# A change to a kernel

A Trainium2 kernel in Tile. Each change is traced through the code before it is run; then its result is given, and at the end why.

## The inputs

From the reference program:

~~~python
D_MODEL = 1024
BATCH = 1
SEQ = 256
DEPTH = 1
MIX_WIDTH = D_MODEL
RET_HEADS = 4
RET_DK = MIX_WIDTH // (2 * RET_HEADS)
RET_DV = MIX_WIDTH // (2 * RET_HEADS)
RET_WIDTH = RET_HEADS * RET_DV
RET_CHUNK = 128
DIFF_HEADS = 4
DIFF_DQK = MIX_WIDTH // (4 * DIFF_HEADS)
DIFF_DV = 2 * DIFF_DQK
DIFF_WIDTH = DIFF_HEADS * DIFF_DV
Q_BLOCK = 128
IN_SPLITS = [RET_HEADS * RET_DK, RET_HEADS * RET_DK, RET_WIDTH, RET_WIDTH,
             DIFF_HEADS * 2 * DIFF_DQK, DIFF_HEADS * 2 * DIFF_DQK, DIFF_WIDTH]
IN_COLS = sum(IN_SPLITS)
IN_OFFSETS = [int(o) for o in np.cumsum(IN_SPLITS)[:-1]]
PEER_HEADS = 8
PEER_TOPK = 16
N_KEYS = 128
N_EXPERTS = N_KEYS * N_KEYS
PEER_DQ = 256
PEER_TOKEN_BLOCK = 128
RMS_EPS = 1e-6
NEG_INF = -1e30
CHUNK = 64
EPS = 1e-6
A_HEADS = 8
A_DK = 128
A_DV = 128
A_QK = A_HEADS * A_DK
A_V = A_HEADS * A_DV
CONV_W = 4
CONV_CH = 2 * A_QK + A_V
B_HEADS = 8
B_DK = 128
B_DV = 128
B_K = B_HEADS * B_DK
B_V = B_HEADS * B_DV
P_HEADS = 8
P_DKEY = 256
def setup_inputs(seed=0):
    out = dict(first_inputs(seed))
    for name, value in second_inputs(seed + 1).items():
        if name != "x":
            out[name + "_2"] = value
    return out
def setup_inputs(seed=0):
    import zlib
    import numpy as np
    out = dict(_drawn_inputs(seed))
    spreads = {}
    factors = {'diff_lambda': 3.109,
     'a_onorm_2': 35.802,
     'b_lower_bound_2': 5.116,
     'b_onorm_2': 41.431,
     'final_norm_2': 22.877,
     'norm2_2': 13.837}
    for name, (base, spread) in spreads.items():
        noise = np.random.default_rng([zlib.crc32(name.encode()), seed]).standard_normal(out[name].shape)
        drawn = base * np.exp(spread * noise) if base else spread * noise
        out[name] = jnp.asarray(drawn.astype(out[name].dtype))
    for name, factor in factors.items():
        out[name] = (out[name] * factor).astype(out[name].dtype)
    return out
~~~

## The kernel

This version passes the check below. Parts that the changes do not touch are left out, as marked.

~~~python
from collections import deque
from contextlib import ExitStack, nullcontext
import numpy as np
import concourse.bass as bass
import concourse.tile as tile
from concourse import mybir
F32 = mybir.dt.float32
FR = mybir.dt.float32r
BF16 = mybir.dt.bfloat16
F16 = mybir.dt.float16
U32 = mybir.dt.uint32
I32 = mybir.dt.int32
ACTF = mybir.ActivationFunctionType
ALU = mybir.AluOpType
AX = mybir.AxisListType
PSUM = bass.MemoryType.PSUM
P = 128
T = 256
D = 1024
NC = 8
EPS = 1e-6
RAW, HI, LO = 3, 3, 3
SPLIT = 64
RET_H = 4
CONST_COLS = {}
def _constants():
# ... lines 27 to 46 left out
        lh.append(np.concatenate([mt, mt], axis=1))
# ... lines 48 to 60 left out
    al = np.zeros((P, 4, 384))
# ... lines 62 to 67 left out
    return np.ascontiguousarray(np.concatenate(cols, axis=1))
CONSTS = _constants()
class K:
    def __init__(self, tc, ins, ctx, plan):
        self.tc, self.nc, self.i = tc, tc.nc, ins
        self.fix = ctx.enter_context(tc.tile_pool(name="fix", bufs=1))
        self.ring = ctx.enter_context(tc.tile_pool(name="ring", bufs=1))
        self.ps = ctx.enter_context(tc.tile_pool(name="ps", bufs=1, space=PSUM))
        self.xh = self.fix.tile([P, NC, T], FR, name="xh")
        self.xl = self.fix.tile([P, NC, T], FR, name="xl")
        self.x = self.fix.tile([P, 2, D], F32, name="x")
        for tt in range(2):
            self.nc.sync.dma_start(out=self.x[:, tt, :], in_=ins["x"][tt])
        self.ident = self.const(self.fix, "ident")
        self.mhalf = self.fix.tile([P, 16], F32, name="mhalf")
        self.nc.vector.memset(self.mhalf, -0.5)
        self.plan = plan
        self.n_dma = self.n_cv = self.n_use = 0
# ... lines 86 to 91 stand in the diff
    def const(self, pool, name, late=False):
        a, b = CONST_COLS[name]
# ... lines 94 to 102 left out
    def bank(self, shape, dt=F32):
        tag = self.free.popleft()
        self.uid += 1
        t = self.ps.tile(shape, dt, tag=tag, name=f"b{tag}")
        return tag, t
# ... lines 108 to 112 left out
    def need(self, n):
        while len(self.free) < n:
            yield
    def done(self, tag):
        self.free.append(tag)
    def spread(self, out, name):
        self.fetch(out, self.i[name].to_broadcast([P, D]), True)
        return out
    def _dma(self):
        n = self.n_dma
        r = self.ring.tile([P, D], F32, tag="raw", name="raw", bufs=RAW)
        self.last_raw = self.nc.sync.dma_start(out=r, in_=self.plan[n]).ins
        self.raw[n] = r
        self.n_dma += 1
# ... lines 127 to 135 stand in the diff
                eng.tensor_tensor(out=l[:, a:b], in0=r[:, a:b], in1=h[:, a:b].bitcast(F32), op=ALU.subtract)
        self.hl[n] = (h, l)
        self.n_cv += 1
    def prefetch(self, ahead=2):
        end = len(self.plan)
        while self.n_cv < min(end, self.n_use + ahead):
            while self.n_dma < min(end, self.n_cv + RAW):
                self._dma()
# ... lines 144 to 149 stand in the diff
            self.prefetch(1)
        self.n_use += 1
        return self.hl.pop(n)
    def tile_ch(self, xh=None, xl=None, tag=None):
        xh, xl = (self.xh, self.xl) if xh is None else (xh, xl)
        h, l = self.weights()
        h = h.rearrange("p (c n) -> p c n", c=NC)
# ... lines 157 to 161 left out
        for c in range(NC):
            xc, yc = (xh[c], xl[c]) if isinstance(xh, list) else (xh[:, c, :], xl[:, c, :])
            for k, (a, b) in enumerate(((h, xc), (h, yc), (l, xc))):
# ... lines 165 to 170 stand in the diff
    def step(self, budget=1.5):
        self.spent -= budget
        while self.bg and self.spent < 0:
            try:
                self.spent += next(self.bg[0]) or 0.0
# ... lines 176 to 210 left out
        while not all(t in self.free for t in tags):
# ... lines 212 to 220 left out
    def acc_tile(self, tt, w, a, first, last, halves=(0, 1)):
        (h, l), (ah, al) = w, a
        ts = slice(tt * P, (tt + 1) * P)
# ... lines 224 to 238 left out
    def square(self, src, junk, acc):
        self.nc.scalar.activation(out=junk, in_=src, func=ACTF.Square, scale=D ** -0.5, accum_out=acc)
    def diagonal(self, out, r):
        self.nc.vector.tensor_scalar(out=out, in0=self.ident, scalar1=r, scalar2=None, op0=ALU.mult)
# ... lines 243 to 245 left out
    def rsqrt(self, out, m):
        return self.nc.gpsimd.tensor_tensor(out=out, in0=m, in1=self.mhalf[:, 0:1], op=ALU.pow)
    def columns(self):
        s = self.fix.tile([P, 8], F32, name="nrm", tag="nrm", bufs=2)
        return [s[:, n:n + 1] for n in range(8)]
    def transposed(self, tt, x, dr):
        nc = self.nc
# ... lines 253 to 292 stand in the diff
        x, s = self.x[:, tt, :], self.columns()
        for dh in range(2):
            hs = self.half(dh)
            self.add_half(tt, dh, None)
            self.square(x[:, hs], xn[:, hs], s[dh])
        for dh in range(2):
            hs = self.half(dh)
            nc.vector.tensor_tensor(out=xg[:, hs], in0=x[:, hs], in1=gn[:, hs], op=ALU.mult)
        nc.vector.tensor_scalar(out=s[4], in0=s[0], scalar1=s[1], scalar2=EPS, op0=ALU.add, op1=ALU.add)
        self.rsqrt(s[6], s[4])
        self.diagonal(xn[:, 0:P], s[6])
        self.transposed(tt, xg, xn[:, 0:P])
    def norm_twice(self, tt, scale, gb, gbn, xg, xgn, xn):
# ... lines 306 to 319 left out
        last = self.rsqrt(s[7], s[5])
# ... lines 321 to 330 left out
    def final(self, tt, scale, gb, xg, xn, out):
        nc = self.nc
        x, s = self.x[:, tt, :], self.columns()
        for dh in range(2):
            hs = self.half(dh)
            self.add_half(tt, dh, scale)
            self.square(x[:, hs], xn[:, hs], s[dh])
        for dh in range(2):
            hs = self.half(dh)
            nc.vector.tensor_tensor(out=xg[:, hs], in0=x[:, hs], in1=gb[:, hs], op=ALU.mult)
        nc.vector.tensor_scalar(out=s[4], in0=s[0], scalar1=s[1], scalar2=EPS, op0=ALU.add, op1=ALU.add)
        self.rsqrt(s[6], s[4])
        self.scaled(xn, xg, s[6])
        for dh in range(2):
            hs = self.half(dh)
            nc.sync.dma_start(out=out[tt][:, hs], in_=xn[:, hs])
BUD = [1.6, 1.6]
CUT = [0, 1024, 640]
# ... lines 349 to 355 stand in the diff
GS = 2.0 ** 15
def topk16(k, values, v16, i16):
# ... lines 358 to 363 left out
class Peer:
    def __init__(self, k, b, *gs):
        self.k, self.b, self.gs = k, b, gs
    def retrieve(self, tk, sc, st, it):
# ... lines 368 to 372 left out
        for tt in range(2):
# ... lines 374 to 400 left out
        for tt in range(2):
# ... lines 402 to 416 left out
            ts = slice(tt * P, (tt + 1) * P)
# ... lines 418 to 429 left out
    def gates(self):
        k, nc = self.k, self.k.nc
        pend = deque()
        for t0 in range(0, T, NB * OT):
            o1, *ow = [self.oh.tile([P, NB, P, OT], F16, name=n, tag=n, bufs=2) for n in ("o1", "ow0", "ow1")]
# ... lines 435 to 446 left out
            while len(pend) > NB * OT // TB or (pend and t0 + NB * OT >= T):
# ... lines 448 to 453 left out
                ts = slice(t1, t1 + TB)
# ... lines 455 to 473 left out
    def run(self, after):
        k, nc = self.k, self.k.nc
        b = self.b
        with ExitStack() as es:
# ... lines 478 to 486 left out
            tks = k.tc.tile_pool(name=f"tk{b}", bufs=1)
            tk = tks.__enter__()
            self.a0 = ap0.tile([P, SPLIT, T], F32, name="a0")
            nc.vector.tensor_copy(out=self.iota, in_=k.const(tk, "iota").unsqueeze(2).to_broadcast([P, P, OT]))
            skT = tk.tile([P, 16, P], F32, name="skT")
# ... lines 492 to 500 stand in the diff
                    nc.tensor.matmul(out=s[:, tt, :], lhsT=q[:, tt * P:(tt + 1) * P], rhs=skT[:, hp, :], start=True, stop=True)
                yield 0.0
                sc = tk.tile([P, 2, P], F32, name="sc", bufs=3)
                nc.scalar.activation(out=sc, in_=s, func=ACTF.Copy)
                k.done(tag)
                yield 0.0
                for tt in range(2):
                    topk16(k, sc[:, tt, :], st[:, tt, hp], it[:, tt, hp])
# ... lines 509 to 518 stand in the diff
                        k.bg.remove(gen)
                k.step(1.0)
                k.prefetch()
            k.lo_cut = CUT[1]
            k.spawn(self.retrieve(tk, None, st, it))
            closed = False
            order = list(range(SPLIT, P)) + list(range(SPLIT))
            parts = deque()
# ... lines 527 to 534 stand in the diff
                    parts.append((h, l))
                return h, l
            for e in range(P):
# ... lines 538 to 544 stand in the diff
                    k.drain()
                    act_parts(0)
                self.gelu(e, k.tile_ch())
                k.step(BUD[0])
# ... lines 549 to 560 stand in the diff
                if n == P - LAST - 4:
                    for m in range(LAST):
                        last.append(act_parts(P - LAST + m))
                a, w = parts.popleft(), k.weights()
# ... lines 565 to 580 stand in the diff
        if next(g, "end") == "end":
            k.bg.remove(g)
def transposed(k, pool, src, name, tag, bufs=1, out=None):
    yield from k.need(1)
    bt, ps = k.bank([P, 2, P])
    for tt in range(2):
        k.nc.tensor.transpose(out=ps[:, tt, :], in_=src[:, tt * P:(tt + 1) * P], identity=k.ident)
    yield
    v = out if out is not None else pool.tile([P, 2, P], F32, name=name, tag=tag, bufs=bufs)
# ... lines 590 to 598 stand in the diff
            wait()
        w, a = k.weights(), (ch[:, c, :], cl[:, c, :])
        if n < len(order) - last:
# ... lines 602 to 612 stand in the diff
    nc = k.nc
# ... lines 614 to 625 stand in the diff
        cl = pool.tile([P, 8, T], FR, name="cl")
        sg = pool.tile([P, 4, T], F32, name="sg")
        ready = set()
        def finish(c, bt, o):
# ... lines 630 to 635 left out
            on = pool.tile([P, 2, P], F32, name="on", tag="on", bufs=2)
# ... lines 637 to 645 left out
            if c < 4:
                y = pool.tile([P, T], F32, name="fy", tag="fy", bufs=2)
                nc.vector.tensor_tensor(out=y, in0=v, in1=sg[:, c, :], op=ALU.mult)
                nc.scalar.activation(out=ch[:, c, :], in_=y, func=ACTF.Copy)
                nc.vector.tensor_tensor(out=cl[:, c, :], in0=y, in1=ch[:, c, :].bitcast(F32), op=ALU.subtract)
            else:
                nc.scalar.activation(out=ch[:, c, :], in_=v, func=ACTF.Copy, scale=sub)
                nc.vector.scalar_tensor_tensor(out=cl[:, c, :], in0=v, scalar=sub, in1=ch[:, c, :].bitcast(F32),
# ... lines 654 to 661 stand in the diff
            for p in range(2):
                nc.tensor.matmul(out=s0[:, p, :], lhsT=q[:, p, 0:P], rhs=kk[:, 0:P], start=True, stop=True)
                nc.tensor.matmul(out=s1[:, p, :], lhsT=q[:, p, P:T], rhs=kk, start=True, stop=True)
# ... lines 665 to 677 left out
            for i, sc in enumerate((sc0, sc1)):
                for p in range(2):
                    nc.scalar.activation(out=sc[:, p, :], in_=sc[:, p, :], func=ACTF.Exp, bias=mx[:, 2 * i + p:2 * i + p + 1],
                                         accum_out=sm[:, i, p:p + 1])
# ... lines 682 to 694 left out
            at = pool.tile([P, 3, P], F32, name="at", tag="at", bufs=2)
# ... lines 696 to 732 left out
        for h in range(4):
            ps = k.tile_ch()
            s = pool.tile([P, T], F32, name="sig", tag="sig", bufs=2)
            sig = nc.scalar.activation(out=s, in_=ps, func=ACTF.Sigmoid).ins
            nc.vector.tensor_tensor(out=sg[:, h, :], in0=ps, in1=s, op=ALU.mult)
# ... lines 738 to 764 stand in the diff
                    if kind + n == "dq" and h == 2:
                        ret = k.const(pool, "ret", True).rearrange("p (h n) -> p h n", h=4)
                    if kind + n == "rq" and h == 0:
# ... lines 768 to 779 stand in the diff
def mix2(k):
    nc = k.nc
    with k.tc.tile_pool(name="m2", bufs=1) as pool:
        Mix2(k, pool).run()
class Mix2:
    def __init__(self, k, pool):
        self.k, self.pool, self.pin = k, pool, None
    def t(self, shape, name, dt=F32, tag=None, bufs=1):
        tag = tag or name
        return self.pool.tile(shape, dt, name=name, tag=tag, bufs=BUFS.get(tag, bufs))
# ... lines 790 to 792 left out
    def columns(self):
        k, nc, pool = self.k, self.k.nc, self.pool
        wr = k.w_ba
        wh = self.t([P, NC, 16], "bah", FR)
        wl = self.t([P, NC, 16], "bal", FR)
# ... lines 798 to 800 left out
        bt, ps = k.bank([16, T])
# ... lines 802 to 809 left out
        bt, ps = k.bank([P, 2, 16])
        for tt in range(2):
# ... lines 812 to 836 left out
        for _ in range(4):
# ... lines 838 to 846 left out
        bt, ps = k.bank([P, 3, H])
        for tt in range(2):
            nc.tensor.matmul(out=ps[:, tt, :], lhsT=self.triu, rhs=g[:, tt, :], start=True, stop=True)
        nc.tensor.matmul(out=ps[:, 2, :], lhsT=self.ones, rhs=g[:, 0, :], start=True, stop=True)
        gc = self.t([P, 2, H], "gc")
# ... lines 852 to 880 left out
        ps, done = k.tile_wide()
# ... lines 882 to 898 left out
        bt, ps = k.bank([P, 2, P])
        for tt in range(2):
# ... lines 901 to 911 left out
    def delta(self, g4):
# ... lines 913 to 935 left out
        dec = self.dec[g4]
        decc = self.t([P, 2, 4, P], "decc", tag="decc")
        for tt in range(2):
            nc.gpsimd.tensor_tensor(out=decc[:, tt], in0=dec[:, tt], in1=bc(ck[:, tt]), op=ALU.mult)
            nc.gpsimd.tensor_tensor(out=dec[:, tt], in0=dec[:, tt], in1=bc(rk[:, tt]), op=ALU.mult)
        for tt in range(2):
            nc.gpsimd.tensor_tensor(out=self.vs[:, tt, hsl], in0=self.vs[:, tt, hsl], in1=bc(irk[:, tt]), op=ALU.mult)
        nc.gpsimd.tensor_tensor(out=self.kt[:, 0, hsl], in0=self.kt[:, 0, hsl], in1=bc(kdr), op=ALU.mult)
# ... lines 944 to 956 stand in the diff
        X = self.t([P, 2, 4, P], "X")
        yield from self.blocks16(lt, X)
# ... lines 959 to 961 left out
        for lev in range(4, 7):
# ... lines 963 to 966 left out
            px = [k.bank([R, 4, P]) for tt in range(2)]
# ... lines 968 to 985 left out
            bt, ps = k.bank([P, 8, 64])
# ... lines 987 to 989 left out
            f = X.rearrange("p t h (b two s) -> p (t h b) two s", two=2, s=s)[:, :, 0, :]
            nc.vector.tensor_tensor(out=f, in0=f, in1=ps.rearrange("p h (b s) -> p (h b) s", s=s), op=ALU.subtract)
# ... lines 992 to 1003 stand in the diff
        u = self.t([P, 4, P], "u", tag="pm")
        yield from k.need(2)
        bt, ps = k.bank([P, 4, P])
        for n, h in enumerate(hs):
            nc.tensor.matmul(out=ps[:, n, :], lhsT=XT[:, 0, n, :], rhs=self.vs[:, 0, h, :], start=True, stop=True)
        bw, pw = k.bank([P, 4, P])
# ... lines 1010 to 1019 left out
        bt, ps = k.bank([P, 4, P])
# ... lines 1021 to 1029 left out
        o0, o1 = lt[:, 0], lt[:, 1]
# ... lines 1031 to 1034 left out
        bt, ps = k.bank([P, 4, P])
# ... lines 1036 to 1049 left out
        bt, ps = k.bank([P, 4, P])
# ... lines 1051 to 1056 left out
        for tt, o in enumerate((o0, o1)):
# ... lines 1058 to 1065 left out
        nc.vector.tensor_tensor(out=fq, in0=rq, in1=f.rearrange("p (a b) -> p a b", a=2), op=ALU.mult)
        for tt, o in enumerate((o0, o1)):
# ... lines 1068 to 1086 stand in the diff
        l8 = lt.rearrange("p t h n -> p (t h) n")
        x8 = X.rearrange("p t h n -> p (t h) n")
        S = self.t([P, 32, 32], "svS", tag="XT")
        nc.gpsimd.memset(S, 0.0)
        nc.gpsimd.memset(X, 0.0)
# ... lines 1092 to 1100 left out
        for b in range(2):
            bs = slice(16 * b, 16 * b + 16)
# ... lines 1103 to 1113 left out
        for b in range(2):
            bs = slice(16 * b, 16 * b + 16)
# ... lines 1116 to 1126 left out
    def hgrn(self, h):
# ... lines 1128 to 1131 left out
        kk = self.t([P, T], "hk", bufs=2)
# ... lines 1133 to 1139 left out
        bt, ps = k.bank([P, 2, P])
        for tt in range(2):
            ts = slice(tt * P, (tt + 1) * P)
# ... lines 1143 to 1147 left out
        last = lambda n: b[:, 64 * n + 63:64 * n + 64]
# ... lines 1149 to 1151 left out
        for n, (sc, bias) in enumerate(((-1.0, s01), (-1.0, last(1)), (1.0, None), (1.0, last(2)))):
            cs = slice(64 * n, 64 * n + 64)
# ... lines 1154 to 1159 left out
        bt, ps = k.bank([P, P])
# ... lines 1161 to 1165 left out
        for lev in range(6, -1, -1):
# ... lines 1167 to 1170 left out
            if lev == 6:
                for n in range(4):
                    cs = slice(64 * n, 64 * n + 64)
# ... lines 1174 to 1210 left out
        bt, o = k.bank([P, 2, P])
# ... lines 1212 to 1218 left out
        for tt in range(2):
# ... lines 1220 to 1222 left out
        on = self.t([P, 2, P], "hon", bufs=2)
# ... lines 1224 to 1228 left out
        bt, ps = k.bank([P, 2, P])
        for tt in range(2):
# ... lines 1231 to 1245 left out
        bt, pt = k.bank([P, 2, P])
        for tt in range(2):
# ... lines 1248 to 1252 left out
    def run(self):
        k, nc, pool = self.k, self.k.nc, self.pool
        self.ready = set()
        self.oah, self.oal = self.t([P, H, T], "oah", FR), self.t([P, H, T], "oal", FR)
# ... lines 1257 to 1263 left out
        self.dec = [self.t([P, 2, 4, P], f"dec{n}") for n in range(2)]
# ... lines 1265 to 1270 left out
        self.bi, self.sgb = self.t([P, 2, H, P], "bi"), self.t([P, H, T], "sgb")
        def after(n=1):
            for _ in range(n):
                pass_round(k, 10)
            k.prefetch()
        def silu(ps, out, scale=None):
            s = self.t([P, T], "ss", tag="c1")
            self.sigmoid(s, ps)
            if scale is None:
# ... lines 1280 to 1285 stand in the diff
            if kind == "c":
                self.conv(h, what)
            elif kind == "a":
# ... lines 1289 to 1304 left out
        with k.tc.issue_after(self.last_sigmoid):
            self.lnexp = k.ln_exp()
        for n in range(2):
            k.spawn(self.chain(n))
        for h in range(H):
            ps = k.tile_ch()
# ... lines 1311 to 1317 stand in the diff
        while not all(("delta", n) in self.ready for n in range(2)):
            pass_round(k, 10)
        self.ga, self.gb = ga, gb = self.t([P, H, T], "ga", tag="qc"), self.t([P, H, T], "gb", tag="kc")
        self.ob = [[self.t([P, 4, T], f"ob{a}{b}", FR, tag=t) for b, t in enumerate(tt)] for a, tt in enumerate((("X", "XT"), ("decc", "ob11")))]
        for n in range(2):
            k.spawn(self.out_chain(n))
# ... lines 1324 to 1333 left out
        self.ready.add("ya")
        while k.bg:
            pass_round(k, 10)
        mh, ml = self.t([P, H, T], "mh", FR, tag="kt"), self.t([P, H, T], "ml", FR, tag="fs")
        obh = [self.ob[c // 4][0][:, c % 4, :] for c in range(8)]
        obl = [self.ob[c // 4][1][:, c % 4, :] for c in range(8)]
# ... lines 1340 to 1346 stand in the diff
                nc.vector.tensor_tensor(out=y, in0=ps, in1=gb[:, j, :], op=ALU.mult)
# ... lines 1348 to 1370 stand in the diff
    def chain(self, n):
        for h in range(n, H, 2):
            yield from self.hgrn(h)
    def out_gate(self):
        while not all(("core", h) in self.ready for h in range(H)):
# ... lines 1376 to 1397 left out
def mix2_out_order():
    for j in range(10):
        if j < 8:
            yield "b", j
        if j > 1:
            yield "w", j - 2
# ... lines 1404 to 1410 stand in the diff
    v_order = list(range(SPLIT, P)) + list(range(SPLIT))
    plan = [i["w_in"][n] for n in range(28)] + [i["w_out"][n * P:(n + 1) * P] for n in MIX1_OUT]
    plan += [i["wq1"][n] for n in range(16)] + [i["u1"][n] for n in range(P)] + [i["v1"][:, n, :] for n in v_order]
    plan += [i["w_in_2"][n] for n in range(80)]
    plan += [i["w_branch_a_2"][n] for n in range(8)]
    for step in mix2_out_order():
        plan.append(i["w_branch_b_2"][step[1]] if step[0] == "b" else i["w_out_2"][step[1] * P:(step[1] + 1) * P])
    plan += [i["wq2"][n] for n in range(16)] + [i["u2"][n] for n in range(P)] + [i["v2"][:, n, :] for n in v_order]
    with ExitStack() as es:
        k = K(tc, ins, es, plan)
# ... lines 1421 to 1453 stand in the diff
        "dt_bias_2": c(a["dt_bias_2"].reshape(1, 8)),
        "a_onorm_2": col(a["a_onorm_2"][0]),
        "b_lower_bound_2": c(a["b_lower_bound_2"].reshape(2, 8, P).transpose(2, 0, 1)),
        "b_onorm_2": col(a["b_onorm_2"][0]),
        "w_branch_a_2": _tiles(a["w_branch_a_2"][0]),
# ... lines 1459 to 1465 stand in the diff
        "final_norm_2": c(a["final_norm_2"].reshape(1, D)),
    }
def kernel(**inputs):
    import concourse.bacc as bacc
    from concourse.bass_utils import run_bass_kernel_spmd
    nc = bacc.Bacc("TRN2", target_bir_lowering=False, num_devices=1)
    arrays = {f"in_{n}_dram": v for n, v in _layout(inputs).items()}
    ins = {n[3:-5]: nc.dram_tensor(n, v.shape, mybir.dt.from_np(v.dtype), kind="ExternalInput").ap() for n, v in arrays.items()}
# ... lines 1474 to 1478 left out
~~~

## The check

Each version is built for the chip and then run in the instruction-level simulator with its race detector on. The run must end, and the outputs must be finite and agree with the reference within bounds. A version can fail by a data race, a semaphore race, a deadlock, NaN or inf, wrong values, a read of memory that it has not written, or a refusal by the build. The simulator fills memory that was never written with NaN and refuses most reads of bytes that still belong to an earlier tile. Tile gives a tile its slot at its first write; tiles of one tag take their slots in the order in which the code first writes them, while other ready work may be reordered; a deadlock over slots is found when the kernel is built.

## Change 1, to the kernel above

~~~diff
--- before.py
+++ after.py
@@ -86,6 +86,7 @@
         self.raw, self.hl = {}, {}
         self.free = deque(["y0", "y1", "y2", "y3", "g0", "g1"])
         self.lo_cut = D
+        self.place = {}
         self.uid = 0
         self.bg, self.later, self.spent = [], [], 0.0
         self.g = self.load(self.fix, "norm_mix_g", [NC])
@@ -127,9 +128,11 @@
     def _conv(self):
         n = self.n_cv
         r = self.raw.pop(n)
-        h = self.ring.tile([P, D], FR, tag="hi", name="hi", bufs=HI)
+        if n in self.place:
+            h, l = self.place.pop(n)
+        else:
+            h, l = (self.ring.tile([P, D], FR, tag=t, name=t, bufs=b) for t, b in (("hi", HI), ("lo", LO)))
         self.nc.scalar.activation(out=h, in_=r, func=ACTF.Copy)
-        l = self.ring.tile([P, D], FR, tag="lo", name="lo", bufs=LO)
         m = self.lo_cut
         for eng, a, b in ((self.nc.vector, 0, m), (self.nc.gpsimd, m, D)):
             if b > a:
@@ -144,6 +147,10 @@
             self._conv()
         while self.n_dma < min(end, self.n_cv + RAW):
             self._dma()
+    def hold(self, n, homes):
+        for m, pair in enumerate(homes):
+            assert self.n_use + n + m >= self.n_cv
+            self.place[self.n_use + n + m] = pair
     def weights(self):
         n = self.n_use
         if n not in self.hl:
@@ -165,6 +172,29 @@
                 self.nc.tensor.matmul(out=ps, lhsT=a[:, c, :], rhs=b,
                                       start=(c == 0 and k == 0), stop=(c == NC - 1 and k == 2))
         return ps
+    def tile_tok(self, tt, w, n, y):
+        h, l = w
+        ts = slice(tt * P, (tt + 1) * P)
+        todo = [(x, b, c2) for x, bs in ((self.xh, (h, l)), (self.xl, (h,))) for c2 in range(2) for b in bs]
+        for m, (x, b, c2) in enumerate(todo):
+            self.nc.tensor.matmul(out=y, lhsT=x[:, 2 * n + c2, ts], rhs=b[:, c2 * 512:c2 * 512 + 512],
+                                  start=(n == 0 and m == 0), stop=(n == 3 and m == len(todo) - 1))
+    def seam(self, norms):
+        self.prefetch(3)
+        norms[0]()
+        ws = [self.weights() for _ in range(3)]
+        self.quads = [self.bank([P, 512])]
+        for n in range(3):
+            self.tile_tok(0, ws[n], n, self.quads[0][1])
+        norms[1]()
+        self.quads.append(self.bank([P, 512]))
+        for n in range(3):
+            self.tile_tok(1, ws[n], n, self.quads[1][1])
+            with self.tc.issue_after(self.last_act):
+                self.prefetch(n + 1)
+        w = self.weights()
+        for tt in range(2):
+            self.tile_tok(tt, w, 3, self.quads[tt][1])
     def spawn(self, gen):
         self.bg.append(gen)
         return gen
@@ -253,40 +283,39 @@
         ts = slice(tt * P, (tt + 1) * P)
         for c4 in range(2):
             tag, ps = self.bank([P, 4, P])
-            cs = slice(c4 * 4, c4 * 4 + 4)
             for c in range(4):
                 cc = c4 * 4 + c
                 nc.tensor.matmul(out=ps[:, c, :], lhsT=x[:, cc * P:(cc + 1) * P], rhs=dr, start=True, stop=True)
-            h = self.xh[:, cs, ts]
-            last = nc.scalar.activation(out=h, in_=ps, func=ACTF.Copy)
-            nc.vector.tensor_tensor(out=self.xl[:, cs, ts], in0=ps, in1=h.bitcast(F32), op=ALU.subtract)
+            for c in range(0, 4, 2):
+                cs = slice(c4 * 4 + c, c4 * 4 + c + 2)
+                h, v = self.xh[:, cs, ts], ps[:, c:c + 2]
+                last = nc.scalar.activation(out=h, in_=v, func=ACTF.Copy)
+                nc.vector.tensor_tensor(out=self.xl[:, cs, ts], in0=v, in1=h.bitcast(F32), op=ALU.subtract)
             self.done(tag)
         self.last_act = last.ins
-    def prefetch_behind(self, ahead=3):
-        with self.tc.issue_after(self.last_act):
-            self.prefetch(ahead)
-    def norm_first(self, g, xn):
+    def norm_first(self, tt, g, xn):
         nc = self.nc
-        banks = [self.bank([P, 2, 2, P]) for c2 in range(4)]
-        for tt in range(2):
-            x, s = self.x[:, tt, :], self.columns()
-            self.square(x[:, 512:D], xn[tt][:, 512:D], s[0])
-            nc.vector.scalar_tensor_tensor(out=xn[tt][:, 0:512], in0=x[:, 0:512], scalar=1.0 / D, in1=x[:, 0:512],
-                                           op0=ALU.mult, op1=ALU.mult, accum_out=s[1])
-            nc.vector.tensor_scalar(out=s[4], in0=s[0], scalar1=s[1], scalar2=EPS, op0=ALU.add, op1=ALU.add)
-            self.rsqrt(s[6], s[4])
-            dr = xn[tt][:, 0:P]
-            self.diagonal(dr, s[6])
-            for c in range(NC):
-                nc.tensor.matmul(out=banks[c // 2][1][:, c % 2, tt, :], lhsT=x[:, c * P:(c + 1) * P], rhs=dr, start=True, stop=True)
-        for c in range(NC):
-            tag, ps = banks[c // 2]
-            v, h = ps[:, c % 2].rearrange("p a b -> p (a b)"), self.xh[:, c, :]
-            last = nc.scalar.activation(out=h, in_=v, func=ACTF.Copy, scale=g[:, c:c + 1])
-            nc.vector.scalar_tensor_tensor(out=self.xl[:, c, :], in0=v, scalar=g[:, c:c + 1], in1=h.bitcast(F32),
-                                           op0=ALU.mult, op1=ALU.subtract)
-            if c % 2:
-                self.done(tag)
+        x, s = self.x[:, tt, :], self.columns()
+        self.square(x[:, 512:D], xn[:, 512:D], s[0])
+        nc.vector.scalar_tensor_tensor(out=xn[:, 0:512], in0=x[:, 0:512], scalar=1.0 / D, in1=x[:, 0:512],
+                                       op0=ALU.mult, op1=ALU.mult, accum_out=s[1])
+        nc.vector.tensor_scalar(out=s[4], in0=s[0], scalar1=s[1], scalar2=EPS, op0=ALU.add, op1=ALU.add)
+        self.rsqrt(s[6], s[4])
+        dr = xn[:, 0:P]
+        self.diagonal(dr, s[6])
+        ts = slice(tt * P, (tt + 1) * P)
+        for c4 in range(2):
+            tag, ps = self.bank([P, 4, P])
+            for c in range(4):
+                cc = c4 * 4 + c
+                nc.tensor.matmul(out=ps[:, c, :], lhsT=x[:, cc * P:(cc + 1) * P], rhs=dr, start=True, stop=True)
+            for c in range(4):
+                cc = c4 * 4 + c
+                h, gc = self.xh[:, cc, ts], g[:, cc:cc + 1]
+                last = nc.scalar.activation(out=h, in_=ps[:, c, :], func=ACTF.Copy, scale=gc)
+                nc.vector.scalar_tensor_tensor(out=self.xl[:, cc, ts], in0=ps[:, c, :], scalar=gc, in1=h.bitcast(F32),
+                                               op0=ALU.mult, op1=ALU.subtract)
+            self.done(tag)
         self.last_act = last.ins
     def norm(self, tt, gn, xg, xn):
         nc = self.nc
@@ -349,7 +378,7 @@
 TB = 4
 OT = 2
 NB = 8 // OT
-LAST = 2
+LAST = 3
 EARLY = 1
 HB = 4
 AB = 2
@@ -492,9 +521,21 @@
             nc.scalar.dma_start(out=skT, in_=k.i[f"sk{b}"])
             st = tk.tile([P, 2, 16, 16], F32, name="st")
             it = tk.tile([P, 2, 16, 16], U32, name="it")
-            def search(hp, ps):
-                q = tk.tile([P, T], F32, name="q", bufs=2)
-                nc.scalar.activation(out=q, in_=ps, func=ACTF.Copy)
+            qt = tk.tile([P, 2, 512], F32, name="qt")
+            for tt, (tag, ps) in enumerate(k.quads):
+                nc.scalar.activation(out=qt[:, tt], in_=ps, func=ACTF.Copy)
+                k.done(tag)
+            def search(hp, ps=None):
+                q = tk.tile([P, T], F32, name="q", bufs=3)
+                if ps is None:
+                    tag, ps = k.bank([P, T])
+                    for tt in range(2):
+                        nc.tensor.transpose(out=ps[:, tt * P:(tt + 1) * P], in_=qt[:, tt, hp * P:(hp + 1) * P], identity=k.ident)
+                    yield 0.0
+                    nc.scalar.activation(out=q, in_=ps, func=ACTF.Copy)
+                    k.done(tag)
+                else:
+                    nc.scalar.activation(out=q, in_=ps, func=ACTF.Copy)
                 yield 0.0
                 tag, s = k.bank([P, 2, P])
                 for tt in range(2):
@@ -509,10 +550,10 @@
                     yield 1.2
             k.prefetch()
             k.lo_cut = CUT[0]
-            for hp in range(16):
+            for hp in range(4, 16):
                 ps = k.tile_ch()
-                for gen in k.bg[:3]:
-                    pass
+                if hp % 3 == 1:
+                    k.spawn(search(hp // 3 - 1))
                 k.spawn(search(hp, ps))
                 for gen in list(k.bg):
                     if next(gen, "end") == "end":
@@ -527,8 +568,10 @@
             def act_parts(n):
                 e = order[n]
                 a = self.a0[:, e, :] if e < SPLIT else self.a1[:, e - SPLIT, :]
-                tags = ("ah", "o1") if n < P - LAST else ("ow0", "ow1")
-                h, l = (self.oh.tile([P, T], FR, name=t, tag=tag, bufs=2) for t, tag in zip(("ah", "al"), tags))
+                if n < P - LAST:
+                    h, l = (self.oh.tile([P, T], FR, name=t, tag=tag, bufs=2) for t, tag in (("ah", "ah"), ("al", "o1")))
+                else:
+                    h, l = (end.tile([P, T], FR, name=f"{t}{n}") for t in ("ah", "al"))
                 nc.scalar.activation(out=h, in_=a, func=ACTF.Copy)
                 nc.vector.tensor_tensor(out=l, in0=a, in1=h.bitcast(F32), op=ALU.subtract)
                 if n < P - LAST:
@@ -538,7 +581,8 @@
                 if not closed and not k.bg:
                     tks.__exit__(None, None, None)
                     closed = True
-                    self.a1 = pool("a1").tile([P, P - SPLIT, T], F32, name="a1")
+                    ap1 = k.tc.tile_pool(name=f"a1{b}", bufs=1)
+                    self.a1 = ap1.__enter__().tile([P, P - SPLIT, T], F32, name="a1")
                     k.spawn(self.gates())
                 assert closed or e < SPLIT
                 if e == P - EARLY:
@@ -549,12 +593,16 @@
                 k.prefetch()
             k.lo_cut = CUT[2]
             k.acc_begin(lambda: k.step(0.1))
-            row = lambda n: self.a1[:, 4 * n:4 * n + 4, :].rearrange("p a b -> p (a b)")
             last = []
             for n in range(P - LAST):
-                if n == 40:
-                    gs = [k.spread(row(m), g) for m, g in enumerate(self.gs)]
-                if n == 60 and len(gs) > 1:
+                if n == P - SPLIT + 2:
+                    ap1.__exit__(None, None, None)
+                    end = pool("end")
+                    row = lambda name, dt=F32: end.tile([P, D], dt, name=name)
+                    gs = [k.spread(row(f"g{m}"), g) for m, g in enumerate(self.gs)]
+                    scratch = [[row(f"x{tt}{m}") for m in range(1 + len(gs))] for tt in range(2)]
+                    k.hold(P - LAST - n, [(row(f"wh{m}", FR), row(f"wl{m}", FR)) for m in range(LAST)])
+                if n == P - 40 and len(gs) > 1:
                     nc.gpsimd.tensor_tensor(out=gs[1], in0=gs[0], in1=gs[1], op=ALU.mult)
                 if n + 1 < P - LAST:
                     act_parts(n + 1)
@@ -565,16 +613,18 @@
                 for tt in range(2):
                     k.acc_tile(tt, w, a, n == 0, False)
                 k.step(BUD[1])
-                k.prefetch()
+                k.prefetch(2 + max(0, (n - (P - LAST - 9)) // 2))
             held = [(k.weights(), a) for a in last]
             i = k.acc_held(0, held)
-            k.prefetch(1)
+            k.prefetch(3)
             with k.tc.issue_after(i):
                 k.acc_held(1, held)
-            for tt in range(2):
-                after(tt, 1.0 / GS, *gs, *(row(len(gs) + 3 * tt + m) for m in range(3)))
+            norms = [lambda tt=tt: after(tt, 1.0 / GS, *gs, *scratch[tt]) for tt in range(2)]
             if k.n_use < len(k.plan):
-                k.prefetch_behind()
+                k.seam(norms)
+            else:
+                for f in norms:
+                    f()
 CUT1 = 640
 def pass_round(k, n):
     for g in list(k.bg[:n]):
@@ -590,9 +640,11 @@
     k.nc.scalar.activation(out=v, in_=ps, func=ACTF.Copy)
     k.done(bt)
     return v
-def out_proj(k, order, ch, cl, ready, last=2):
+def out_proj(k, order, ch, cl, ready, homes):
     wait = lambda: pass_round(k, 4)
+    last = len(homes)
     k.acc_begin(wait)
+    k.hold(len(order) - last, homes)
     ws = []
     for n, c in enumerate(order):
         while c not in ready:
@@ -602,11 +654,11 @@
             for tt in range(2):
                 k.acc_tile(tt, w, a, n == 0, False)
             wait()
-            k.prefetch()
+            k.prefetch(min(3 + n, last + 3))
         else:
             ws.append((w, a))
     i = k.acc_held(0, ws)
-    k.prefetch(1)
+    k.prefetch(3)
     with k.tc.issue_after(i):
         k.acc_held(1, ws)
 def mix1(k):
@@ -614,12 +666,15 @@
     k.lo_cut = CUT1
     k.prefetch(1)
     with k.tc.tile_pool(name="m1", bufs=1) as pool:
-        k.norm_first(k.g, [pool.tile([P, D], F32, name="xn", tag="xn", bufs=2) for tt in range(2)])
-        k.prefetch_behind()
+        k.seam([lambda tt=tt: k.norm_first(tt, k.g, pool.tile([P, D], F32, name="xn", tag="xn", bufs=2)) for tt in range(2)])
+        vt = pool.tile([P, 2, 4, P], F32, name="vt")
+        for tt, (tag, ps) in enumerate(k.quads):
+            nc.scalar.activation(out=vt[:, tt].rearrange("p h n -> p (h n)"), in_=ps, func=ACTF.Copy)
+            k.done(tag)
+        k.prefetch()
         half = k.const(pool, "half", True)
         sub = pool.tile([P, 1], F32, name="sub")
         k.fetch(sub, k.i["diff_subln_g"], True)
-        nc.vector.tensor_scalar(out=sub, in0=sub, scalar1=1.0 - (0.8 - 0.6), scalar2=None, op0=ALU.mult)
         dl = pool.tile([P, 4, 64], F32, name="dl")
         k.fetch(dl, k.i["diff_lambda"].to_broadcast([P, 256]).rearrange("p (a b) -> p a b", a=4), True)
         ch = pool.tile([P, 8, T], FR, name="ch")
@@ -654,8 +709,8 @@
                                                op0=ALU.mult, op1=ALU.subtract)
             k.done(bt)
             ready.add(c)
-        def diff(h, q, kk, vch):
-            v = yield from transposed(k, pool, vch, "dv", "v", 2)
+        def diff(h, q, kk):
+            v = vt[:, :, h, :]
             yield from k.need(2)
             b0, s0 = k.bank([P, 2, P])
             b1, s1 = k.bank([P, 2, T])
@@ -738,27 +793,32 @@
             if h == 0:
                 alibi = k.const(pool, "alibi", True).rearrange("p (h n) -> p h n", h=4)
             k.prefetch()
-        pr = pool.tile([P, 2, 64], F32, name="pr")
-        d2 = dl.rearrange("p (a two) b -> p a two b", two=2)
-        nc.vector.tensor_tensor(out=pr, in0=d2[:, :, 0, :], in1=d2[:, :, 1, :], op=ALU.mult)
         lam = pool.tile([P, 3], F32, name="lam")
-        nc.vector.tensor_reduce(out=lam[:, 0:2], in_=pr, axis=AX.X, op=ALU.add)
-        with k.tc.issue_after(sig):
-            nc.scalar.activation(out=lam[:, 0:2], in_=lam[:, 0:2], func=ACTF.Exp)
         mlam = lam[:, 2:3]
-        def lam_last():
+        def lambdas():
+            yield
+            yield
+            yield
+            pr = pool.tile([P, 2, 64], F32, name="pr")
+            d2 = dl.rearrange("p (a two) b -> p a two b", two=2)
+            nc.vector.tensor_tensor(out=pr, in0=d2[:, :, 0, :], in1=d2[:, :, 1, :], op=ALU.mult)
+            nc.vector.tensor_reduce(out=lam[:, 0:2], in_=pr, axis=AX.X, op=ALU.add)
+            with k.tc.issue_after(sig):
+                nc.scalar.activation(out=lam[:, 0:2], in_=lam[:, 0:2], func=ACTF.Exp)
+            nc.vector.tensor_scalar(out=sub, in0=sub, scalar1=1.0 - (0.8 - 0.6), scalar2=None, op0=ALU.mult)
             yield
             yield
             nc.vector.tensor_tensor(out=lam[:, 2:3], in0=lam[:, 1:2], in1=lam[:, 0:1], op=ALU.subtract)
             nc.vector.tensor_scalar(out=lam[:, 2:3], in0=lam[:, 2:3], scalar1=0.8 - 0.6, scalar2=None, op0=ALU.subtract)
-        k.spawn(lam_last())
+        k.spawn(lambdas())
         for kind, work in (("d", diff), ("r", retain)):
             for h in range(4):
                 got = []
-                for n in "qkv":
+                parts = "qk" if kind == "d" else "qkv"
+                for n in parts:
                     ps = k.tile_ch()
                     got.append(halves(ps) if kind + n == "dq" else taken(ps, kind + n))
-                    if n == "v":
+                    if n == parts[-1]:
                         k.spawn(work(h, *got))
                     pass_round(k, 4)
                     pass_round(k, 4)
@@ -768,12 +828,10 @@
                         k.load_mix2()
                     k.prefetch()
         gn = k.spread(pool.tile([P, D], F32, name="gn"), "norm_ffn_g")
-        out_proj(k, MIX1_OUT, ch, cl, ready)
-        for tt in range(2):
-            k.norm(tt, gn, *(pool.tile([P, D], F32, name=n, tag=n, bufs=2) for n in ("xg", "xn")))
-        k.prefetch_behind()
+        out_proj(k, MIX1_OUT, ch, cl, ready, [[pool.tile([P, D], FR, name=f"w{a}{b}") for b in range(2)] for a in range(LAST)])
+        k.seam([lambda tt=tt: k.norm(tt, gn, *(pool.tile([P, D], F32, name=n, tag=n, bufs=2) for n in ("xg", "xn"))) for tt in range(2)])
 MIX1_OUT = [4, 5, 6, 7, 0, 1, 2, 3]
-MIX1_TILES = [12, 13, 14, 15] + [b + h for h in range(4) for b in (16, 20, 24)] + [b + h for h in range(4) for b in (0, 4, 8)]
+MIX1_TILES = [12, 13, 14, 15] + [b + h for h in range(4) for b in (16, 20)] + [b + h for h in range(4) for b in (0, 4, 8)]
 H = 8
 CUT2 = [640, 640]
 BUFS = {"c0": 3, "c1": 3, "c2": 2}
@@ -944,13 +1002,14 @@
         nc.gpsimd.tensor_tensor(out=self.kt[:, 1, hsl], in0=self.kt[:, 1, hsl], in1=bc(self.eg[:, hsl]), op=ALU.mult)
         yield
         for other, d in ((self.kc, decc), (self.qc, dec)):
-            for tt in range(2):
+            yield from k.need(2)
+            banks = [k.bank([P, 4, P]) for tt in range(2)]
+            for tt, (bt, ps) in enumerate(banks):
                 ts = slice(tt * P, (tt + 1) * P)
-                yield from k.need(1)
-                bt, ps = k.bank([P, 4, P])
                 for n, h in enumerate(hs):
                     nc.tensor.matmul(out=ps[:, n, :], lhsT=self.kc[:, h, ts], rhs=other[:, h, ts], start=True, stop=True)
-                yield
+            yield
+            for tt, (bt, ps) in enumerate(banks):
                 nc.vector.tensor_tensor(out=d[:, tt], in0=ps, in1=d[:, tt], op=ALU.mult)
                 k.done(bt)
         lt, aqk = decc, dec
@@ -992,12 +1051,13 @@
             k.done(bt)
             yield
         XT = self.t([P, 2, 4, P], "XT")
-        for tt in range(2):
-            yield from k.need(1)
-            bt, px = k.bank([P, 4, P])
+        yield from k.need(2)
+        banks = [k.bank([P, 4, P]) for tt in range(2)]
+        for tt, (bt, px) in enumerate(banks):
             for h in range(4):
                 nc.tensor.transpose(out=px[:, h, :], in_=X[:, tt, h, :], identity=k.ident)
-            yield
+        yield
+        for tt, (bt, px) in enumerate(banks):
             nc.scalar.activation(out=XT[:, tt], in_=px, func=ACTF.Copy)
             k.done(bt)
         yield
@@ -1068,19 +1128,20 @@
             nc.vector.tensor_tensor(out=o, in0=o, in1=bc(fq[:, tt]), op=ALU.mult)
         while "a_gate" not in self.ready:
             yield
-        for tt, o in enumerate((o0, o1)):
-            ts = slice(tt * P, (tt + 1) * P)
-            yield from k.need(1)
-            bt, ps = k.bank([P, 4, P])
+        yield from k.need(2)
+        banks = [k.bank([P, 4, P]) for tt in range(2)]
+        for (bt, ps), o in zip(banks, (o0, o1)):
             for n in range(4):
                 nc.tensor.transpose(out=ps[:, n, :], in_=o[:, n, :], identity=k.ident)
-            yield
+        yield
+        for tt, (bt, ps) in enumerate(banks):
+            ts = slice(tt * P, (tt + 1) * P)
             y = self.t([P, 4, P], "oy", tag="pm2")
             nc.vector.tensor_tensor(out=y, in0=ps, in1=self.sga[:, hsl, ts], op=ALU.mult)
             k.done(bt)
             nc.scalar.activation(out=self.oah[:, hsl, ts], in_=y, func=ACTF.Copy)
             nc.gpsimd.tensor_tensor(out=self.oal[:, hsl, ts], in0=y, in1=self.oah[:, hsl, ts].bitcast(F32), op=ALU.subtract)
-            yield
+        yield
         self.ready.add(("delta", g4))
     def blocks16(self, lt, X):
         nc = self.k.nc
@@ -1280,6 +1341,10 @@
                 nc.vector.tensor_tensor(out=out, in0=ps, in1=s, op=ALU.mult)
             else:
                 nc.vector.scalar_tensor_tensor(out=out, in0=ps, scalar=scale, in1=s, op0=ALU.mult, op1=ALU.mult)
+        for tt, (tag, ps) in enumerate(k.quads):
+            nc.scalar.activation(out=self.bi[:, tt, 0:4, :].rearrange("p h n -> p (h n)"), in_=ps, func=ACTF.Copy)
+            k.done(tag)
+        self.ready.update(("b_i", h) for h in range(4))
         k.lo_cut = CUT2[0]
         next(k.spawn(self.columns()))
         for kind, h, what in mix2_in_order():
@@ -1311,7 +1376,7 @@
             nc.scalar.activation(out=self.sgb[:, h, :], in_=ps, func=ACTF.Copy)
             after(2)
         k.spawn(self.out_gate())
-        for h in range(H):
+        for h in range(4, H):
             ps = k.tile_ch()
             k.spawn(self.token_value(h, ps))
             after(2)
@@ -1340,7 +1405,10 @@
         k.acc_begin(None)
         gn = k.spread(self.t([P, D], "gn", tag="ax"), "norm2_2")
         held = []
-        for what, j in mix2_out_order():
+        cut = lambda t: [t[:, 4 * n:4 * n + 4, :].rearrange("p a b -> p (a b)") for n in range(2)]
+        k.hold(16 - LAST, [cut(self.oah), cut(self.oal), [self.t([P, D], f"wd{n}", FR, tag=f"dec{n}") for n in range(2)]])
+        for n, (what, j) in enumerate(mix2_out_order()):
+            ahead = 2 + min(LAST + 1, max(0, (n - 4) // 2))
             if what == "b":
                 ps = k.tile_ch(obh, obl)
                 y = self.t([P, T], "by", tag="c0")
@@ -1348,23 +1416,21 @@
                 nc.vector.tensor_tensor(out=y, in0=y, in1=mx[:, j, :], op=ALU.add)
                 nc.scalar.activation(out=mh[:, j, :], in_=y, func=ACTF.Copy)
                 nc.vector.tensor_tensor(out=ml[:, j, :], in0=y, in1=mh[:, j, :].bitcast(F32), op=ALU.subtract)
-                k.prefetch()
+                k.prefetch(ahead)
                 continue
             w, a = k.weights(), (mh[:, j, :], ml[:, j, :])
-            if j < 6:
+            if j < 8 - LAST:
                 for tt in range(2):
                     k.acc_tile(tt, w, a, j == 0, False)
-                k.prefetch()
+                k.prefetch(ahead)
             else:
                 held.append((w, a))
         i = k.acc_held(0, held)
-        k.prefetch(1)
+        k.prefetch(3)
         with k.tc.issue_after(i):
             k.acc_held(1, held)
         xg, xn = self.t([P, 2, D], "xg", tag="bi"), self.t([P, 2, D], "xn", tag="sgb")
-        for tt in range(2):
-            k.norm(tt, gn, xg[:, tt], xn[:, tt])
-        k.prefetch_behind()
+        k.seam([lambda tt=tt: k.norm(tt, gn, xg[:, tt], xn[:, tt]) for tt in range(2)])
     def both(self):
         yield from self.delta(0)
         yield from self.delta(1)
@@ -1404,7 +1470,7 @@
 _A = 3072 + 16
 _PART = lambda b: [_A + b * 1024 + h * 128 for h in range(8)]
 MIX2_COLS = ([w * 1024 + h * 128 if kind == "c" else _PART("af".index(kind))[h] for kind, h, w in mix2_in_order()]
-             + _PART(3) + _PART(4) + _PART(2) + _PART(5) + _PART(6))
+             + _PART(3) + _PART(4) + _PART(2)[4:] + _PART(5) + _PART(6))
 def program(tc, ins, out):
     nc = tc.nc
     i = ins
@@ -1421,33 +1487,36 @@
         mix1(k)
         Peer(k, 1, "final_norm_g", "norm1_2").run(k.norm_twice)
         mix2(k)
-        Peer(k, 2, "final_norm_2").run(lambda *a: k.final(*a[:5], out))
+        Peer(k, 2, "final_norm_2").run(lambda *a: k.final(*a, out))
 def _tiles(w):
     n = w.shape[1] // P
     return np.ascontiguousarray(w.reshape(NC, P, n, P).transpose(2, 1, 0, 3)).reshape(n, P, D)
+def _quads(w):
+    return np.ascontiguousarray(w.reshape(4, 2, P, 512).transpose(0, 2, 1, 3)).reshape(4, P, D)
 def _layout(a):
     a = {n: np.asarray(v) for n, v in a.items()}
     c = np.ascontiguousarray
     col = lambda g: c(g.reshape(-1, P).T)
     table = lambda u: c(u.reshape(P, P, NC, P).transpose(1, 3, 2, 0)).reshape(P, P, D)
     picked = lambda w, cols: np.concatenate([w[:, n:n + P] for n in cols], axis=1)
+    queries = lambda w: np.concatenate([_quads(w[:, 0:512]), _tiles(w[:, 512:])])
     w2 = a["w_in_2"][0]
     return {
         "x": a["x"].reshape(2, P, D),
         "consts": CONSTS,
         "norm_mix_g": col(a["norm_mix_g"][0]),
-        "w_in": _tiles(picked(a["w_in"][0], [n * P for n in MIX1_TILES])),
+        "w_in": np.concatenate([_quads(a["w_in"][0][:, 24 * P:28 * P]), _tiles(picked(a["w_in"][0], [n * P for n in MIX1_TILES]))]),
         "diff_lambda": c(a["diff_lambda"].reshape(1, 256)),
         "diff_subln_g": col(a["diff_subln_g"][0]),
         "w_out": c(a["w_out"][0]),
         "norm_ffn_g": c(a["norm_ffn_g"].reshape(1, D)),
-        "wq1": _tiles(a["peer_wq"][0]),
+        "wq1": queries(a["peer_wq"][0]),
         "sk1": c(a["peer_subkeys"][0].transpose(3, 0, 1, 2)).reshape(P, 16, P),
         "u1": table(a["peer_u"][0]),
         "v1": c(a["peer_v"][0]).reshape(P, P, D),
         "final_norm_g": c(a["final_norm_g"].reshape(1, D)),
         "norm1_2": c(a["norm1_2"].reshape(1, D)),
-        "w_in_2": _tiles(picked(w2, MIX2_COLS)),
+        "w_in_2": np.concatenate([_quads(w2[:, _PART(2)[0]:_PART(2)[4]]), _tiles(picked(w2, MIX2_COLS))]),
         "w_ba": c(w2[:, 3072:3088].reshape(NC, P, 16).transpose(1, 0, 2)),
         "conv_a_2": c(a["conv_a_2"][0].reshape(4, 24, P).transpose(2, 1, 0)),
         "a_log_2": c(a["a_log_2"].reshape(1, 8)),
@@ -1459,7 +1528,7 @@
         "w_branch_b_2": _tiles(a["w_branch_b_2"][0]),
         "w_out_2": c(a["w_out_2"][0]),
         "norm2_2": c(a["norm2_2"].reshape(1, D)),
-        "wq2": _tiles(a["w_pq_2"][0]),
+        "wq2": queries(a["w_pq_2"][0]),
         "sk2": c(a["sub_keys_2"][0].transpose(3, 1, 0, 2)).reshape(P, 16, P),
         "u2": table(a["expert_u_2"][0]),
         "v2": c(a["expert_v_2"][0]).reshape(P, P, D),
~~~

### Trace

1. The diff in order.
- `place` and `hold` send chosen weight tiles to homes outside ring tags `hi`/`lo`.
- `tile_tok`/`seam` multiply four "quad" weight tiles into two [P,512] PSUM banks.
- `transposed` copies in pairs of chunks; `norm_first` becomes one call per `tt`.
- `LAST` goes 2→3.
- Peer: `qt`, `search` with `ps=None`, pool `a1` closed early, pool `end`, new prefetch depths.
- `out_proj`: homes, deeper prefetch.
- mix1: `vt`, `lambdas`, `diff` without its v tile.
- mix2: paired banks in `delta`, quads into `bi`, homes on `oah`, `oal`, `dec0`, `dec1`.
- Host layout: `_quads`, `MIX1_TILES`, `MIX2_COLS`, `queries`.

2. Layout. `_quads` does `reshape(4, 2, P, 512).transpose(0, 2, 1, 3)`: tile n, partition p, column c2*512+j holds row 256n+128c2+p. `tile_tok` pairs it with `x[:, 2 * n + c2, ts]`, the same rows. Counts: w_in 4+4+8+12 = 28. Mix 2: the plan keeps 80; four values become four quads, so the sum is unchanged. Queries: 4 quads + 12 tiles = 16, with `range(4, 16)` taking 12. The v columns 24P..28P are the seventh split, diff v. The layout agrees.

3. PSUM of `tile_tok`. Start is set at n=0, m=0 on a whole 512-column fp32 bank, 2 KiB, and stop at n=3, m=5. The Trainium skill's PSUM page says the first matmul's flag clears the bits of that bank; each quad has its own bank, so tt=0 and tt=1 do not clear each other. Between calls only the other `tt`, the norm banks and converts intervene.

4. Does the free list run dry in `seam`? `free` has six tags. If the accumulators take four, two remain; `transposed` takes one and returns it, twice. `norms[0]` goes through `add_half`, then one quad bank is taken; `norms[1]` needs one at a time, then the second quad is taken. At least one tag is always there. Both are given back by the copies at the start of Peer, mix1 and mix2.

5. Ring in `seam`. `prefetch(3)` converts 0,1,2 into three slots. `weights()` three times gives n_use=3. After `tile_tok(1, ws[0])`, `prefetch(1)` converts tile 3 into the slot of tile 0, whose last reader is already written. The next trips take the slots of 1 and 2. The last `weights()` is tile 3. `issue_after(self.last_act)` orders converts behind the second norm's last copy, which does not depend on them. There is no cycle.

6. `out_proj`, relative numbers, homes at 5,6,7. n=0: n_use=1, depth 3, converts up to 3: ring 1,2,3. n=1: up to 5: ring 2,3,4, home 5. n=2: up to 7. n=3: up to 9: ring 4,8,9. n=4: up to 10: ring 8,9,10. Held tiles 5,6,7 sit in homes. Three slots suffice, and the assert holds (base+5 against n_cv ≤ base+2).

7. Peer's end, homes at 125,126,127. `hold` at n=66 gives 66+59=125, correct. Depth is 2+(n-116)//2. n=119: ring 120,121,122. n=120: depth 4, tiles 121 to 124, four against `HI`=3. Does that deadlock? Tile 124's first write needs tile 121 released, by the matmuls of n=121. Those need weights 121, already converted, and parts 121, made at the head of n=120 in older `ah`/`o1` tiles. Nothing there waits for 124, and other ready work may pass it, so it is only a stall. n=121: ring 122,123,124. n=124: up to 130: ring 128,129,130. It closes.

8. mix2's end. Order: b0 b1 b2 w0 b3 w1 b4 w2 b5 w3 b6 w4 b7 w5 w6 w7, so w5..w7 are 13,14,15 = 16-`LAST`. n=8: depth 4, tiles 9,10,11,12, four again; 12 waits for w3 (tile 9), whose `mh[:, 3]` came from b3 long before. n=12: ring 16,17,18. Home shapes: halves of [P,8,T] are 1024 columns, and `dec` is 2*4*128 = 1024 fp32. The printed readers of these buffers come earlier.

9. Closing `a1` at n=66: `act_parts(n+1)` runs ahead, so order[0..63], the e≥64 rows, were read by n=62. `tks` closed before `ap1` opened and `end` opens after it closes, so nesting is kept. Size of `end` for b=1: gs 2 rows, scratch 2*3 = 6, homes 6, giving 14*4096 = 57344 bytes; six [P,T] tiles add 6144, total 63488 against a1's 65536. It fits where a1 stood. Arguments: `norm_twice` takes two gains and three scratch; `final` one and two. Both match.

10. `search`. hp 4,7,10,13 spawn 0,1,2,3. `qt` is token-major; the fp32 transposes put dims on partitions as `q` needs. Banks are held one trip at a time by a few generators, below six. `retrieve` is spawned after all of them and `k.step` serves bg[0] first, so `st`/`it` are filled. `tks` exits only on an empty `bg`.

11. `delta` pairs: `yield from k.need(2)` holds nothing while waiting, then two banks are taken without a yield between. The writes of `XT`, `d` and `oah` keep their operands. `y` on tag `pm2` turns over after its readers, which do not depend on the next `y`.

12. `lambdas` against `diff`. Is `mlam` written before it is read? Round 4 emits the products, Exp and `sub` scale; round 6 emits `mlam`. `diff(0)` is spawned before round 3, without the former `transposed` yields. Its first step makes scores, then masks, exp and combination follow. `lambdas` stands ahead in `bg`, so a read at the fourth step (round 6) or later is safe. The yields between are in lines left out, so no printed line shows an early read. `sub` is scaled in round 4, before `finish` at the end of a chain.

13. `vt[:, :, h, :]` is [P,2,P] token-major, what the transposed v was. `bi[:, tt, 0:4, :]` likewise, with `ready` updated for heads 0-3, while heads 4-7 keep `token_value`. Space of the mix1 pool grows 26 KiB, and its total cannot be formed.

14. Weighing: layout, rings, banks and homes agree, and the two four-tile moments only stall. The riskiest access is the `mlam` read of step 12, helped by `lambdas` being first in `bg`; its exact step is unprinted. mix1 space is the other remainder. The forecast is a pass, with moderate confidence.

Verdict before the run: it passes the check (chance of passing: 70 in 100).

### Result

The version passed the check.

## Why change 1 passed

A near version deadlocked:

~~~text
DeadlockException: Deadlock detected!
Tile ah_10696 (needed by I-10698, InstActivation from kernel.py::573) is waiting for a slot of tag 'ow0' of pool 'oh1' (bufs=2); all of that tag's slots are held by ah_10688, ah_10692.
Tile raw_10931 (needed by I-10932, InstDMACopy from kernel.py::125) is waiting for a slot of tag 'raw' (without tag= or offset=, a tile's tag is its name) of pool 'ring' (bufs=3); all of that tag's slots are held by raw_10764, raw_10783, raw_10790.
If the tiles on a line above must be live at the same time, raise bufs= for their tag or give some of them another tag.
  line 1540, in kernel: with tile.TileContext(nc, schedule_with_timeline_sim=True) as tc:
~~~

From that version to this one (the hunks that bear on the fault; 2 others are left out):

~~~diff
--- before.py
+++ after.py
@@ -569,6 +569,8 @@
                 e = order[n]
                 a = self.a0[:, e, :] if e < SPLIT else self.a1[:, e - SPLIT, :]
-                tags = ("ah", "o1") if n < P - LAST else ("ow0", "ow1")
-                h, l = (self.oh.tile([P, T], FR, name=t, tag=tag, bufs=2) for t, tag in zip(("ah", "al"), tags))
+                if n < P - LAST:
+                    h, l = (self.oh.tile([P, T], FR, name=t, tag=tag, bufs=2) for t, tag in (("ah", "ah"), ("al", "o1")))
+                else:
+                    h, l = (end.tile([P, T], FR, name=f"{t}{n}") for t in ("ah", "al"))
                 nc.scalar.activation(out=h, in_=a, func=ACTF.Copy)
                 nc.vector.tensor_tensor(out=l, in0=a, in1=h.bitcast(F32), op=ALU.subtract)
@@ -580,5 +582,6 @@
                     tks.__exit__(None, None, None)
                     closed = True
-                    self.a1 = pool("a1").tile([P, P - SPLIT, T], F32, name="a1")
+                    ap1 = k.tc.tile_pool(name=f"a1{b}", bufs=1)
+                    self.a1 = ap1.__enter__().tile([P, P - SPLIT, T], F32, name="a1")
                     k.spawn(self.gates())
                 assert closed or e < SPLIT
@@ -591,13 +594,14 @@
             k.lo_cut = CUT[2]
             k.acc_begin(lambda: k.step(0.1))
-            row = lambda n: self.a1[:, 4 * n:4 * n + 4, :].rearrange("p a b -> p (a b)")
             last = []
-            flat = lambda n: row(n).bitcast(FR)
             for n in range(P - LAST):
-                if n == P - 16:
-                    k.hold(16 - LAST, [(flat(8 + 2 * m), flat(9 + 2 * m)) for m in range(LAST)])
-                if n == 40:
-                    gs = [k.spread(row(m), g) for m, g in enumerate(self.gs)]
-                if n == 60 and len(gs) > 1:
+                if n == P - SPLIT + 2:
+                    ap1.__exit__(None, None, None)
+                    end = pool("end")
+                    row = lambda name, dt=F32: end.tile([P, D], dt, name=name)
+                    gs = [k.spread(row(f"g{m}"), g) for m, g in enumerate(self.gs)]
+                    scratch = [[row(f"x{tt}{m}") for m in range(1 + len(gs))] for tt in range(2)]
+                    k.hold(P - LAST - n, [(row(f"wh{m}", FR), row(f"wl{m}", FR)) for m in range(LAST)])
+                if n == P - 40 and len(gs) > 1:
                     nc.gpsimd.tensor_tensor(out=gs[1], in0=gs[0], in1=gs[1], op=ALU.mult)
                 if n + 1 < P - LAST:
~~~

The place most easily broken is the set of held activation pairs in Peer, because `LAST` goes from 2 to 3. At `n == P - LAST - 4` the loop calls `act_parts` for 125, 126 and 127. All three pairs stay live until `acc_held(0, held)` and `acc_held(1, held)` have read them.

The near version still drew them from `("ow0", "ow1")` with `bufs=2`. The third `ah` needs a slot that only the release of an earlier one can give. That release waits for `acc_held(1, held)`, issued behind `acc_held(0, held)`, which also takes the third pair. The message names this exactly: `ah_10696` waits on tag `ow0`, held by `ah_10688` and `ah_10692`. The `raw` line is likely a knock-on behind the stalled ACT work. The rule, slots per tag against tiles live at once, comes from the message.

Here `end.tile([P, T], FR, name=f"{t}{n}")` gives each tile its own name and so its own tag. The pool has room because `ap1.__exit__` runs at n = 66, after the last `a1` row was read at n = 62. For b=1, `end` needs 63488 bytes where `a1` took 65536. The kernel before the change kept the shared tags safely because `LAST = 2` matched `bufs=2`.

On a chip. No chip run of this version is shown, and a pass in the simulator leaves that open.

The trace in hindsight. The forecast was right. Step 9 came closest to deciding it: it counted six separate [P,T] tiles in `end` and added 57344 + 6144 = 63488 bytes correctly. It never asked whether three held pairs could have met a two-slot tag, so the risk that the near version shows was closed without being named. Steps 7 and 8 recount correctly; the four-tile moments at n=120 and n=8 caused no build deadlock. Step 4 rested on the left-out accumulator lines, step 12 on the left-out yields of `diff`, and step 13 on a pool total that cannot be formed. The pass settles these doubts for the build and the simulator only.

To carry over. When a change raises the number of tiles held to the end of a loop, such as `LAST`, count the tiles live at once under each tag against its `bufs`, for the activation pairs as well as the weights.
